# A change to a kernel

A Trainium2 kernel in raw Bass. Each change is traced through the code before it is run; then its result is given, and at the end why.

## The inputs

From the reference program:

~~~python
D_MODEL = 2048
BATCH = 1
SEQ = 256
DEPTH = 2
DEC_BATCH = 8
DEC_SEQ = 4
PAST_LEN = 2048
PAGE_SIZE = 128
N_MIXERS = 2
N_S5_LAYERS = (DEPTH + N_MIXERS - 1) // N_MIXERS
N_LRU_LAYERS = DEPTH // N_MIXERS
S5_GROUP = 16
S5_GROUPS = D_MODEL // S5_GROUP
S5_STATE = 64
S5_DT_MIN = 1e-3
S5_DT_MAX = 1e-1
D_RNN = D_MODEL
LRU_HEADS = 8
LRU_BLOCK = D_RNN // LRU_HEADS
CONV_WIDTH = 4
LRU_C = 8.0
LRU_MIN_RAD = 0.9
LRU_MAX_RAD = 0.999
PEER_HEADS = 8
N_KEYS = 128
N_EXPERTS = N_KEYS * N_KEYS
D_KEY = 256
D_HALF = D_KEY // 2
TOPK = 16
PEER_TOKEN_BLOCK = 128
RMS_EPS = 1e-6
kernel_name = "s5_rglru_peer_hybrid_step"
~~~

The reference program's inputs, by name, type and shape:

~~~text
x_prompt: float32 [1, 256, 2048]
x_sample: float32 [8, 4, 2048]
state_s5_re: float32 [1, 8, 128, 64]
state_s5_im: float32 [1, 8, 128, 64]
state_lru_h: float32 [1, 8, 2048]
state_lru_conv: float32 [1, 8, 3, 2048]
norm_mix: float32 [2, 2048]
norm_ffn: float32 [2, 2048]
norm_final: float32 [2048]
s5_lam_re: float32 [1, 128, 64]
s5_lam_im: float32 [1, 128, 64]
s5_log_dt: float32 [1, 128]
s5_b_re: float32 [1, 128, 64, 16]
s5_b_im: float32 [1, 128, 64, 16]
s5_c_re: float32 [1, 128, 16, 64]
s5_c_im: float32 [1, 128, 16, 64]
s5_d: float32 [1, 2048]
s5_w_glu: float32 [1, 2048, 2048]
s5_b_glu: float32 [1, 2048]
lru_w_in: float32 [1, 2048, 4096]
lru_conv_w: float32 [1, 4, 2048]
lru_conv_b: float32 [1, 2048]
lru_w_a: float32 [1, 8, 256, 256]
lru_b_a: float32 [1, 8, 256]
lru_w_i: float32 [1, 8, 256, 256]
lru_b_i: float32 [1, 8, 256]
lru_lam: float32 [1, 2048]
lru_w_out: float32 [1, 2048, 2048]
peer_w_q: float32 [2, 2048, 2048]
peer_sub_keys: float32 [2, 8, 2, 128, 128]
peer_u: float32 [2, 16384, 2048]
peer_v: float32 [2, 16384, 2048]
~~~

## The kernel

This version passes the check below. Parts that the changes do not touch are left out, as marked.

~~~python
from contextlib import ExitStack
import concourse.bass as bass
from concourse import mybir
F32 = mybir.dt.float32
I32 = mybir.dt.int32
U32 = mybir.dt.uint32
ALU = mybir.AluOpType
ACT = mybir.ActivationFunctionType
AX_X = mybir.AxisListType.X
P = 128
D = 2048
KT = D // P
SEQ = 256
SB, ST = 8, 4
NS = SB * ST
NT = SEQ + NS
TILES = 3
COPIES = P // NS
BANK = 512
GROUP = 4
PI = 3.14159265358979
TWO_PI_LOW = 6.283185
ROUND = 12582912.0
EPS = 1e-6
LOWEST = -3.0e38
# ... lines 26 to 33 stand in the diff
PICKS = HEADS * TOPK
RING = 8
COLS = 2 * PICKS + PICKS // COPIES
ROUNDS_OF = [PICKS // RING, PICKS // RING, PICKS // COPIES // RING]
ROUND_AT = [0, PICKS // RING, 2 * PICKS // RING]
ROUNDS = COLS // RING
V_D, V_BGLU, V_CW, V_CB, V_BA, V_BI, V_LAM, V_N = 0, 1, 2, 6, 7, 8, 9, 10
def token_cols(t):
    return slice(t * P, (t + 1) * P) if t < 2 else slice(SEQ, NT)
class Steps:
    def __init__(self):
        self.base, self.i, self.per, self.n = 0, 0, 0, 0
    def enter(self, i, per):
        self.base, self.i, self.per, self.n = self.base + self.n, i, per, 0
    def leave(self, rounds):
        assert self.n == self.per, (self.n, self.per)
        self.base, self.i, self.per, self.n = self.base + rounds * self.per, 0, 0, 0
# ... lines 51 to 53 left out
def hybrid_step(nc, x, norms, slabs, chan, s5_vec, s5_bc, s5_h0, lru_in, u0, v0, u1, v1,
                y_out, ys_out, s5p_out, s5s_out, lru_out):
    experts_u, experts_v = [u0, u1], [v0, v1]
    with ExitStack() as ctx:
        def sb(name, shape, dt=F32):
            return ctx.enter_context(nc.sbuf_tensor(name, shape, dt))
        def sem(name):
            return ctx.enter_context(nc.semaphore(name))
        X = sb("X", [P, TILES, D])
        HN = sb("HN", [P, TILES, D])
        HT = sb("HT", [P, KT, NT])
        W = sb("W", [P, WRING, D])
        GB = sb("GB", [P, 2, D])
        CH = sb("CH", [P, V_N, KT])
        arena = sb("arena", [P, 22528])
        ident = sb("ident", [P, P])
        repsum = sb("repsum", [P, P])
        iota = sb("iota", [P, SEQ])
        cst = sb("cst", [P, 2])
        ixs = sb("ixs", [P, RING], I32)
        nrm = sb("nrm", [P, 12])
        ps = ctx.enter_context(nc.psum_tensor("ps", [P, 8, BANK], F32))
        hn_flat = HN[:].rearrange("p a b -> p (a b)")
        def view(at, n, base=None):
            return (arena if base is None else base)[:, at:at + n]
# ... lines 79 to 82 left out
        BC = view(8320, 1024).rearrange("p (h c n) -> p h c n", h=2, c=4)
        BX = view(9344, 256).rearrange("p (c n) -> p c n", c=2)
        BT = view(9600, 256).rearrange("p (c n) -> p c n", c=2)
        CN = view(9856, 256).rearrange("p (h n) -> p h n", h=2)
        DD = view(10112, 256).rearrange("p (h n) -> p h n", h=2)
        BS = view(10368, 512).rearrange("p (h c q b t) -> p h c q b t", h=2, c=2, q=QK, b=SB)
        BSF = view(10368, 512).rearrange("p (h c n) -> p h c n", h=2, c=2)
        SF = view(10880, 128).rearrange("p (c q) -> p c q", c=2)
        PT = view(11008, 512).rearrange("p (n m) -> p n m", n=4)
        UX = view(11520, QK * NT).rearrange("p (q n) -> p q n", q=QK)
        PRD = view(12672, 1024).rearrange("p (q t) -> p q t", q=QK)
        COS = view(13696, 2048).rearrange("p (h q t) -> p h q t", h=2, q=QK)
# ... lines 95 to 104 stand in the diff
        XBS = view(9216 + KT * (SEQ + 3), KT * SB * 7).rearrange("p (k b n) -> p k b n", k=KT, b=SB)
        TH = view(9216, KT * NT).rearrange("p (k n) -> p k n", k=KT)
        RA = view(14256, KT * NT).rearrange("p (k n) -> p k n", k=KT)
        IG = hn_flat[:, 0:KT * NT].rearrange("p (k n) -> p k n", k=KT)
        LIN = view(18864, 512)
        LCONV = view(18864, 384).rearrange("p (k b n) -> p k b n", k=KT, b=SB)
        LH0 = view(18864 + 384, 128).rearrange("p (k b) -> p k b", k=KT)
# ... lines 112 to 117 stand in the diff
        REPQ = view(4608, D)
        SC = view(6656, D)
        SCW = view(8704, D)
        OH = view(10752, D)
# ... lines 122 to 127 left out
        ABF = view(14080, 256)
# ... lines 129 to 132 left out
        ring = view(0, RING * D).rearrange("p (r d) -> p r d", r=RING)
        ACC = view(18432, D)
        GI = view(20480, 384).bitcast(I32)
        GG = view(20864, 384)
# ... lines 137 to 143 stand in the diff
        gain_in = sem("gain_in")
        consts = sem("consts")
        slab_in = [sem(f"slab_in{r}") for r in range(WRING)]
        slab_done = sem("slab_done")
        bank_read = sem("bank_read")
        norm_sq, norm_v, norm_rt, norm_h = sem("norm_sq"), sem("norm_v"), sem("norm_rt"), sem("norm_h")
        norm_tp, norm_ht = sem("norm_tp"), sem("norm_ht")
        glu_out = sem("glu_out")
# ... lines 152 to 158 stand in the diff
        s5_tab, s5_p, s5_y, s5_yg = sem("s5_tab"), sem("s5_p"), sem("s5_y"), sem("s5_yg")
        s5_sf, s5_zero, stores = sem("s5_sf"), sem("s5_zero"), sem("stores")
        y_stored, top_go, pool_go = sem("y_stored"), sem("top_go"), sem("pool_go")
        lru_pad, lru_xb, lru_xc, lru_st = sem("lru_pad"), sem("lru_xb"), sem("lru_xc"), sem("lru_st")
        gate_mm, gate_ev, lru_sp, lru_a = sem("gate_mm"), sem("gate_ev"), sem("lru_sp"), sem("lru_a")
        lru_th, lru_v, lru_rt, lru_y = sem("lru_th"), sem("lru_v"), sem("lru_rt"), sem("lru_y")
        lru_hs = sem("lru_hs")
        key_rep, key_mm, key_sc, tile_top = sem("key_rep"), sem("key_mm"), sem("key_sc"), sem("tile_top")
        soft_in, soft_exp, picks_ready = sem("soft_in"), sem("soft_exp"), sem("picks_ready")
        row_in = [sem(f"row_in{r}") for r in range(RING)]
        row_used, index_set, gather_go = sem("row_used"), sem("index_set"), sem("gather_go")
        dots, act_g, peer_acc, peer_sum, peer_x = sem("dots"), sem("act_g"), sem("peer_acc"), sem("peer_sum"), sem("peer_x")
        block = ctx.enter_context(nc.Block())
# ... lines 172 to 180 stand in the diff
                    sp.dma_start(W[:, r, :], slabs[bass.ds(g * WRING + r, 1)].rearrange("a p n -> p (a n)")).then_inc(slab_in[r], 16)
            for n in range(SLABS // WRING * WRING, SLABS):
                sp.wait_ge(slab_done, n - WRING + 1)
                sp.dma_start(W[:, n % WRING, :], slabs[n]).then_inc(slab_in[n % WRING], 16)
            for t in range(2):
                sp.wait_ge(norm_h, 12 + t + 1)
                sp.dma_start(y_out[t], HN[:, t, :]).then_inc(y_stored, 16)
            sp.wait_ge(norm_h, 15)
            sp.dma_start(ys_out, HN[0:NS, 2, :]).then_inc(y_stored, 16)
            sp.wait_ge(y_stored, 16 * 3)
        @block.gpsimd
        def _(pool):
            st = Steps()
            for n in range(2):
# ... lines 195 to 204 stand in the diff
                                    pattern=[[-1, P]], channel_multiplier=1).then_inc(consts, 1)
            for c in range(-COPIES + 1, COPIES):
                nc.gpsimd.affine_select(out=repsum[:], in_=repsum[:], compare_op=ALU.not_equal, fill=1.0,
                                        base=-NS * c, pattern=[[-1, P]], channel_multiplier=1).then_inc(pstep, 1)
# ... lines 209 to 223 stand in the diff
                t = [PT[:, n, :].rearrange("p (q n) -> p q n", q=QK) for n in range(4)]
                for n, (c, e) in enumerate([(0, 0), (1, 1), (0, 1), (1, 0)]):
# ... lines 226 to 235 stand in the diff
                s = [S0[:, c, bass.ds(k * QK, QK), :] for c in range(2)]
                t = [PT[:, n, 0:QK * SB].rearrange("p (q b) -> p q b", q=QK) for n in range(4)]
                for step in range(ST):
                    for n, (c, e) in enumerate([(0, 0), (1, 1), (0, 1), (1, 0)]):
                        ins = nc.gpsimd.tensor_tensor(t[n], a[c], s[e], ALU.mult)
# ... lines 241 to 247 left out
                    ins = nc.gpsimd.tensor_tensor(s[1], s[1], t[2], ALU.add)
                    if step < ST - 1:
                        ins.then_inc(pstep, 1)
                        pool.wait_ge(pstep, st.next())
                        pool.sem_inc(pool_go, 1)
                ins.then_inc(s5_bsd, 1)
                pool.wait_ge(s5_bsd, k + 1)
                pool.sem_inc(pool_go, 1)
                for c in range(2):
# ... lines 257 to 272 stand in the diff
            pool.wait_ge(stores, 32)
            pool.sem_inc(s5_zero, 1)
            def gathers(layer):
                for n in ((2, 3) if layer == 0 else (4,)):
                    pool.wait_ge(norm_h, 3 * (n - 1))
# ... lines 278 to 300 left out
        def _(pe):
# ... lines 302 to 314 left out
            def product(slab, n0, groups, rhs):
                with pe.Fori(0, groups) as g:
                    for r in range(GROUP):
                        slot = (slab + r) % WRING
                        pe.wait_ge(slab_in[slot], g * 16 + 16 * ((slab + r) // WRING + 1))
                        pe.wait_ge(bank_read, g * GROUP + (n0 + r + 1))
                        for k in range(KT):
                            mm = nc.tensor.matmul(ps[:, r % 2, 0:NT], W[:, slot, P * k:P * (k + 1)], rhs[:, k, :],
                                                  start=(k == 0), stop=(k == KT - 1))
                        mm.then_inc(slab_done, 1)
            def mixer_out(o, src, rep):
                for t in range(TILES):
                    if t == 2:
                        pe.wait_ge(mix_rep, o + 1)
                    for g in range(GROUP):
                        n = 12 * o + 4 * t + g
                        if n >= 2:
                            pe.wait_ge(mix_x, n - 1)
                        for e in range(4):
                            k = 4 * g + e
                            part = src[:, k, t * P:(t + 1) * P] if t < 2 else rep[:, P * k:P * (k + 1)]
                            mm = nc.tensor.transpose(ps[:, 2 + n % 2, P * e:P * (e + 1)], part, ident[:])
                        mm.then_inc(mix_tp, 1)
            def scores(layer):
                slab = (SLAB_KEY0, SLAB_KEY1)[layer]
                slot = slab % WRING
                pe.wait_ge(slab_in[slot], 16 * (slab // WRING + 1))
                pe.wait_ge(bank_read, (16 if layer == 0 else 80) + 16 + 2)
                for t in range(TILES):
# ... lines 344 to 347 left out
                    for j in range(LISTS):
                        q = QT[:, j, t * P:(t + 1) * P] if t < 2 else REPQ[:, P * j:P * (j + 1)]
                        mm = nc.tensor.matmul(ps[:, 4 + j // 4, P * (j % 4):P * (j % 4 + 1)], q,
# ... lines 351 to 411 left out
            pe.wait_ge(norm_ht, 24)
            product(SLAB_Q0, 16, 4, HT)
            scores(0)
# ... lines 415 to 423 stand in the diff
                for b in range(8):
                    n = 8 * s + b
# ... lines 426 to 428 left out
                    for e in range(2):
                        at = P * (2 * b + e)
                        mm = nc.tensor.matmul(ps[:, n % 2, 0:NT], W[:, slot, at:at + P], XC[:, 2 * head + e, :],
                                              start=(e == 0), stop=(e == 1))
# ... lines 433 to 438 stand in the diff
            mixer_out(1, OT1, REP1)
            norm_transposes(3)
            pe.wait_ge(norm_ht, 48)
            product(SLAB_Q1, 80, 4, HT)
# ... lines 443 to 445 left out
        def _(act):
            act.dma_start(CH[:].rearrange("p v k -> p (v k)"), chan).then_inc(small_in, 16)
            act.dma_start(vecs, s5_vec).then_inc(s5_in, 16)
            act.dma_start(S0[:].rearrange("p c q b -> p (c q b)"), s5_h0).then_inc(s5_in, 16)
# ... lines 450 to 480 stand in the diff
            lrdt = par[12][:, 0:64]
            act.wait_ge(s5_in, 32)
            A(dte, dt, ACT.Exp).then_inc(s5_pa, 1)
            act.wait_ge(s5_pv, 1)
            A(tnh, lrdt, ACT.Tanh, scale=0.5).then_inc(s5_pa, 1)
            act.wait_ge(consts, 2)
            act.wait_ge(s5_pv, 2)
            A(s1, phi[:, 0:64], ACT.Sin, scale=TWO_PI_LOW).then_inc(s5_pa, 1)
            A(sh, phi[:, 0:64], ACT.Sin, scale=TWO_PI_LOW / 2).then_inc(s5_pa, 1)
# ... lines 490 to 504 stand in the diff
                A(COS[:, slot], PRD, ACT.Sin, scale=-TWO_PI_LOW, bias=cst[:, 0:1]).then_inc(s5_tab, 1)
            def gelu_y(k):
# ... lines 507 to 544 stand in the diff
                    act.wait_ge(slab_done, g * GROUP + (SLAB_GLU + r + 1))
                    act.wait_ge(glu_out, g * GROUP + (r + 1))
                    A(SIG[:, r, :], ps[:, r % 2, 0:NT], ACT.Sigmoid,
                      bias=CH[:, V_BGLU, bass.ds(g * GROUP + r, 1)]).then_inc(bank_read, 1)
# ... lines 549 to 555 stand in the diff
                        act.wait_ge(slab_done, g * GROUP + (slab + r + 1))
                        A(dst[:, bass.ds(g * GROUP + r, 1), :].rearrange("p a n -> p (a n)"), ps[:, r % 2, 0:NT],
                          ACT.Copy).then_inc(bank_read, 1)
            def peer(layer):
                act.wait_ge(s5_zero, layer + 1)
# ... lines 561 to 563 left out
                for t in range(TILES):
                    act.wait_ge(key_mm, 3 * layer + t + 1)
                    if t > 0:
                        act.wait_ge(tile_top, 3 * layer + t)
                    A(SC, ps[:, 4:8, :].rearrange("p b n -> p (b n)"), ACT.Copy).then_inc(key_sc, 1)
                    act.wait_ge(soft_in, 3 * layer + t + 1)
                    A(GE2, GE, ACT.Exp).then_inc(soft_exp, 1)
                act.wait_ge(dots, layer + 1)
# ... lines 572 to 596 stand in the diff
                    head, gate, jt = 2 * s + b // 4, b // 2 % 2, b % 2
                    ch = 2 * head + jt
                    act.wait_ge(gate_mm, n + 1)
                    A((RA, IG)[gate][:, ch, :], ps[:, n % 2, 0:NT], ACT.Sigmoid,
                      bias=CH[:, (V_BA, V_BI)[gate], ch:ch + 1]).then_inc(gate_ev, 1)
            act.wait_ge(lru_sp, 5)
            act.wait_ge(gate_ev, 32)
            act.wait_ge(lru_st, 1)
# ... lines 605 to 622 stand in the diff
            st = Steps()
            dve.sem_inc(row_used, RING)
            dve.sem_inc(glu_out, GROUP)
            def settle(ins):
                ins.then_inc(vstep, 1)
                dve.wait_ge(vstep, st.next())
# ... lines 629 to 652 stand in the diff
            phi, lrdt = par[10], par[12][:, 0:64]
            e1, den, nr, t1, t2, dec, trn, t3 = (par[n][:, 0:64] for n in range(13, 21))
            V.memset(UX, 0.0)
            V.memset(phi, 0.0).then_inc(vstep, 1)
# ... lines 657 to 682 left out
            V.tensor_tensor(fr, fr, t1, ALU.add)
            settle(V.tensor_tensor(fi, fi, t2, ALU.subtract))
            V.tensor_tensor(fr, fr, den, ALU.mult)
# ... lines 686 to 697 stand in the diff
                im = ps[:, 2:4, :].rearrange("p b (q t) -> p (b q) t", q=2)
                cos, sin = COS[:, h], SIN[:, h]
                V.tensor_tensor(M[0], re, cos, ALU.mult)
                V.tensor_tensor(M[1], im, sin, ALU.mult)
                V.tensor_tensor(M[2], im, cos, ALU.mult)
                V.tensor_tensor(M[3], re, sin, ALU.mult).then_inc(s5_bur, 1)
                dve.wait_ge(s5_bur, k + 1)
                V.tensor_tensor(M[0], M[0], M[1], ALU.add)
                settle(V.tensor_tensor(M[2], M[2], M[3], ALU.subtract))
                for src, dst in ((M[0], M[1]), (M[2], M[3])):
                    for q in range(QK):
# ... lines 709 to 734 stand in the diff
                for r in range(GROUP):
                    dve.wait_ge(bank_read, g * GROUP + (r + 3))
# ... lines 737 to 745 stand in the diff
                vs, ws, bs, ix = lists(values, n, w), lists(work, n, w), lists(best, n, TOPK), lists(index, n, TOPK)
                for j in range(n):
                    ins = V.max(bs[j][:, 0:8], vs[j])
                settle_all(ins)
                for j in range(n):
                    V.max_index(ix[j][:, 0:8], bs[j][:, 0:8], vs[j])
                    ins = V.match_replace(ws[j], bs[j][:, 0:8], vs[j], LOWEST)
                settle_all(ins)
                for j in range(n):
                    ins = V.max(bs[j][:, 8:16], ws[j])
                settle_all(ins)
                for j in range(n):
                    ins = V.max_index(ix[j][:, 8:16], bs[j][:, 8:16], ws[j])
# ... lines 759 to 795 left out
            def peer(layer):
# ... lines 797 to 824 left out
                for t in range(TILES):
                    to = X[:, t, :] if t < 2 else ACC
                    with dve.Fori(0, ROUNDS_OF[t]) as i:
                        first = base + ROUND_AT[t]
                        for r in range(RING):
                            dve.wait_ge(row_in[r], i * 16 + 16 * (first + 1))
# ... lines 831 to 843 stand in the diff
            dve.wait_ge(lru_sp, 4)
            settle(V.tensor_scalar(LS[4], LS[2], -1.0, None, ALU.add))
# ... lines 846 to 852 left out
            settle(V.tensor_tensor(LS[3], LS[3], LS[4], ALU.add))
            V.tensor_scalar(LS[5], LS[3], 8.0, None, ALU.mult)
# ... lines 855 to 861 stand in the diff
                op = XC[:, bass.ds(k, 1), 0:SEQ].rearrange("p a n -> p (a n)")
                os_ = XC[:, bass.ds(k, 1), SEQ:NT].rearrange("p a (b n) -> p (a b) n", b=SB)
                one = bass.ds(k, 1)
# ... lines 865 to 870 left out
            V.tensor_copy(LOUT[:, 16:64].rearrange("p (k n) -> p k n", k=KT), XBP[:, :, SEQ:SEQ + 3])
            V.tensor_copy(LOUT[:, 192:576].rearrange("p (k b n) -> p k b n", k=KT, b=SB), XBS[:, :, :, 4:7]).then_inc(lru_st, 1)
            dve.sem_inc(lru_xc, 1)
# ... lines 874 to 882 stand in the diff
            with dve.Fori(0, KT) as k:
                one = bass.ds(k, 1)
                V.tensor_tensor_scan(XC[:, one, 0:SEQ].rearrange("p a n -> p (a n)"),
# ... lines 886 to 891 left out
            for n in range(ST):
                settle(V.tensor_tensor(LT, ra_s[:, :, :, n], prev, ALU.mult))
                settle(V.tensor_tensor(hs_s[:, :, :, n], bx_s[:, :, :, n], LT, ALU.add))
# ... lines 895 to 907 stand in the diff
    from concourse import mybir as _mybir
    from concourse.bass_utils import run_bass_kernel_spmd as _run
    a = {k: np.asarray(v) for k, v in inputs.items()}
    def column_slabs(w):
        n = w.shape[1] // P
        return w.reshape(KT, P, n, P).transpose(2, 1, 0, 3).reshape(n, P, D)
# ... lines 914 to 921 stand in the diff
    chan = np.concatenate([channels(v) for v in (
        a["s5_d"][0], a["s5_b_glu"][0], *a["lru_conv_w"][0], a["lru_conv_b"][0],
        a["lru_b_a"][0].reshape(-1), a["lru_b_i"][0].reshape(-1), a["lru_lam"][0])], axis=1)
# ... lines 925 to 935 left out
    s5_bc = np.stack(bc, axis=2).transpose(1, 0, 2, 3).reshape(KT, P, 4 * P)
# ... lines 937 to 969 left out
~~~

## The check

Each version is built for the chip and then run in the instruction-level simulator with its race detector on. The run must end, and the outputs must be finite and agree with the reference within bounds. A version can fail by a data race, a semaphore race, a deadlock, NaN or inf, wrong values, a read of memory that it has not written, or a refusal by the build. The simulator fills memory that was never written with NaN and refuses most reads of bytes that still belong to an earlier tile. The race detector takes semaphore waits and drains, with what follows from them, as order. Queue order serves between TensorE's matmuls and transposes, except in the row-tile case below; on another engine it does not order a compute instruction's write after an earlier compute instruction's read, whatever the distance. It also counts as data races, when nothing orders them, two engines on one PSUM bank and 32-partition quadrant, reads included; two matmuls from different row tiles of one tiling mode into one bank and quadrant; and two Pool instructions in which different Q7 cores both read or both write the same 16 partitions, the cores being counted from each operand's start partition. A wait on an engine's compute instruction covers its earlier compute instructions. Most reads of SBUF or PSUM bytes last written under another tensor's name are refused, padding included.

## Change 1, to the kernel above

~~~diff
--- before.py
+++ after.py
@@ -26,8 +26,8 @@
 S5_Q = 64
 QK = 4
 QC = 32
-SLAB_GLU, SLAB_Q0, SLAB_KEY0, SLAB_IN = 0, 16, 32, 33
-SLAB_GATE, SLAB_OUT, SLAB_Q1, SLAB_KEY1, SLABS = 65, 69, 85, 101, 102
+SLAB_GLU, SLAB_Q0, SLAB_KEY0, SLAB_XB, SLAB_GATE = 0, 16, 32, 33, 49
+SLAB_IN, SLAB_OUT, SLAB_Q1, SLAB_KEY1, SLABS = 53, 69, 85, 101, 102
 WRING = 4
 HEADS, TOPK, NKEYS = 8, 16, 128
 LISTS = 2 * HEADS
@@ -95,10 +95,11 @@
         SIN = view(15744, 2048).rearrange("p (h q t) -> p h q t", h=2, q=QK)
         M = [view(17792 + 1024 * n, 1024).rearrange("p (q t) -> p q t", q=QK) for n in range(4)]
         PR = [hn_flat[:, 1024 * n:1024 * (n + 1)].rearrange("p (q t) -> p q t", q=QK) for n in range(4)]
+        PRY = hn_flat[:, 4096:5120].rearrange("p (q t) -> p q t", q=QK)
         vecs = view(21888, 192)
         SIG = view(17792, 4 * NT).rearrange("p (n m) -> p n m", n=4)
-        OT0 = hn_flat[:, 0:KT * NT].rearrange("p (k n) -> p k n", k=KT)
-        REP0 = view(12672, D)
+        OT0 = view(13056, KT * NT).rearrange("p (k n) -> p k n", k=KT)
+        REP0 = view(18944, D)
         GT = view(0, KT * NT).rearrange("p (k n) -> p k n", k=KT)
         XC = view(4608, KT * NT).rearrange("p (k n) -> p k n", k=KT)
         XBP = view(9216, KT * (SEQ + 3)).rearrange("p (k n) -> p k n", k=KT)
@@ -112,6 +113,7 @@
         LOUT = view(19376, 576)
         LT = view(19952, 128).rearrange("p (k b) -> p k b", k=KT)
         LS = [view(20080 + 16 * n, 16) for n in range(8)]
+        LV = view(20208, KT // 2 * NT).rearrange("p (k n) -> p k n", k=KT // 2)
         OT1 = XC
         REP1 = view(14256, D)
         QT = view(0, KT * NT).rearrange("p (k n) -> p k n", k=KT)
@@ -137,7 +139,7 @@
         AV = view(21248, 384)
         WG = view(21632, 384)
         A8 = view(22016, RING)
-        x_in = sem("x_in")
+        x_in = [sem(f"x_in{t}") for t in range(TILES)]
         small_in = sem("small_in")
         s5_in = sem("s5_in")
         lru_in_sem = sem("lru_in_sem")
@@ -152,7 +154,7 @@
         mix_rep, mix_tp, mix_x = sem("mix_rep"), sem("mix_tp"), sem("mix_x")
         vstep, pstep, astep = sem("vstep"), sem("pstep"), sem("astep")
         s5_pa, s5_pv = sem("s5_pa"), sem("s5_pv")
-        s5_bc_in = [sem("s5_bc_in0"), sem("s5_bc_in1")]
+        s5_b_in, s5_c_in = [sem("s5_b_in0"), sem("s5_b_in1")], [sem("s5_c_in0"), sem("s5_c_in1")]
         s5_bx, s5_bt, s5_btc, s5_ux = sem("s5_bx"), sem("s5_bt"), sem("s5_btc"), sem("s5_ux")
         s5_cn, s5_dd, s5_bu, s5_bur = sem("s5_cn"), sem("s5_dd"), sem("s5_bu"), sem("s5_bur")
         s5_bsc, s5_bsd, s5_prod, s5_f = sem("s5_bsc"), sem("s5_bsd"), sem("s5_prod"), sem("s5_f")
@@ -172,9 +174,22 @@
         @block.sync
         def _(sp):
             for t in range(TILES):
-                sp.dma_start(X[:, t, :], x[t]).then_inc(x_in, 16)
+                sp.dma_start(X[:, t, :], x[t]).then_inc(x_in[t], 16)
+            def s5_bc_tile(i, h, first):
+                k = 2 * i + h
+                for part, slot_in, used in ((0, s5_b_in, s5_bx), (1, s5_c_in, s5_y)):
+                    if not first:
+                        sp.wait_ge(used, k - 1)
+                    sp.dma_start(BC[:, h, 2 * part:2 * part + 2, :].rearrange("p c n -> p (c n)"),
+                                 s5_bc[bass.ds(k, 1), :, 2 * P * part:2 * P * (part + 1)].rearrange("a p n -> p (a n)")
+                                 ).then_inc(slot_in[h], 16)
+            for h in range(2):
+                s5_bc_tile(0, h, True)
             for r in range(WRING):
                 sp.dma_start(W[:, r, :], slabs[r]).then_inc(slab_in[r], 16)
+            with sp.Fori(1, KT // 2) as i:
+                for h in range(2):
+                    s5_bc_tile(i, h, False)
             with sp.Fori(1, SLABS // WRING) as g:
                 for r in range(WRING):
                     sp.wait_ge(slab_done, g * WRING + (r - WRING + 1))
@@ -195,10 +210,11 @@
                 pool.dma_start(GB[:, n, :], norms[n:n + 1, :].partition_broadcast(P)).then_inc(gain_in, 16)
             nc.gpsimd.memset(ident[:], 0.0).then_inc(pstep, 1)
             nc.gpsimd.memset(repsum[:], 0.0).then_inc(pstep, 1)
-            nc.gpsimd.memset(cst[:], PI / 2).then_inc(pstep, 1)
+            nc.gpsimd.memset(cst[:, 0:1], PI / 2).then_inc(pstep, 1)
+            nc.gpsimd.memset(cst[:, 1:2], ROUND).then_inc(pstep, 1)
             nc.gpsimd.iota(iota[:], [[1, SEQ]], base=0, channel_multiplier=0,
                            allow_small_or_imprecise_dtypes=True).then_inc(pstep, 1)
-            for _ in range(3):
+            for _ in range(4):
                 st.next()
             pool.wait_ge(pstep, st.next())
             nc.gpsimd.affine_select(out=ident[:], in_=ident[:], compare_op=ALU.not_equal, fill=1.0, base=0,
@@ -209,15 +225,12 @@
                 pool.wait_ge(pstep, st.next())
             pool.sem_inc(consts, 1)
             abr, abi, fr, fi = par[0], par[1], par[2], par[3]
-            def s5_tile(i, h, first):
+            def diagonal(i, h):
+                nc.gpsimd.tensor_tensor(DD[:, h, :], ident[:], CH[:, V_D, bass.ds(2 * i + h, 1)].to_broadcast([P, P]),
+                                        ALU.mult).then_inc(s5_dd, 1)
+            def discrete_b(i, h, first):
                 k = 2 * i + h
-                if not first:
-                    pool.wait_ge(s5_y, k - 1)
-                pool.dma_start(BC[:, h, :, :].rearrange("p c n -> p (c n)"),
-                               s5_bc[bass.ds(k, 1)].rearrange("a p n -> p (a n)")).then_inc(s5_bc_in[h], 16)
-                nc.gpsimd.tensor_tensor(DD[:, h, :], ident[:], CH[:, V_D, bass.ds(k, 1)].to_broadcast([P, P]),
-                                        ALU.mult).then_inc(s5_dd, 1)
-                pool.wait_ge(s5_bc_in[h], (i + 1) * 16)
+                pool.wait_ge(s5_b_in[h], (i + 1) * 16)
                 pool.sem_inc(pool_go, 1)
                 b = [BC[:, h, c, :].rearrange("p (q n) -> p q n", q=QK) for c in range(2)]
                 f = [w[:, bass.ds(k * QK, QK)].unsqueeze(2).to_broadcast([P, QK, QC]) for w in (fr, fi)]
@@ -226,10 +239,13 @@
                     ins = nc.gpsimd.tensor_tensor(t[n], b[c], f[e], ALU.mult)
                 ins.then_inc(pstep, 1)
                 pool.wait_ge(pstep, st.next())
-                pool.wait_ge(s5_bt, k)
+                if not first:
+                    pool.wait_ge(s5_bt, k)
                 nc.gpsimd.tensor_tensor(BX[:, 0, :], PT[:, 0, :], PT[:, 1, :], ALU.subtract)
                 nc.gpsimd.tensor_tensor(BX[:, 1, :], PT[:, 2, :], PT[:, 3, :], ALU.add).then_inc(s5_bx, 1)
                 pool.wait_ge(s5_bx, k + 1)
+            def sample_states(i, h):
+                k = 2 * i + h
                 pool.wait_ge(s5_bsc, k + 1)
                 pool.sem_inc(pool_go, 1)
                 a = [w[:, bass.ds(k * QK, QK)].unsqueeze(2).to_broadcast([P, QK, SB]) for w in (abr, abi)]
@@ -257,16 +273,30 @@
                     ins = nc.gpsimd.tensor_copy(SSO[:, c, bass.ds(k * QK, QK), :], s[c])
                 ins.then_inc(pstep, 1)
                 pool.wait_ge(pstep, st.next())
+            def s5_tile(i, h, first=False, last=False):
+                nxt = (i, 1) if h == 0 else (i + 1, 0)
+                if not last:
+                    discrete_b(*nxt, False)
+                sample_states(i, h)
+                if not last:
+                    if not first:
+                        pool.wait_ge(s5_y, 2 * i + h)
+                        pool.sem_inc(pool_go, 1)
+                    diagonal(*nxt)
             pool.wait_ge(small_in, 16)
             pool.wait_ge(s5_pv, 3)
+            diagonal(0, 0)
+            discrete_b(0, 0, True)
             per_tile = 1 + 3 * ST
-            for h in range(2):
-                s5_tile(0, h, True)
-            with pool.Fori(1, KT // 2) as i:
-                st.enter(i - 1, 2 * per_tile + 0)
-                for h in range(2):
-                    s5_tile(i, h, False)
-            st.leave(KT // 2 - 1)
+            s5_tile(0, 0, True)
+            s5_tile(0, 1)
+            with pool.Fori(1, KT // 2 - 1) as i:
+                st.enter(i - 1, 2 * per_tile)
+                s5_tile(i, 0)
+                s5_tile(i, 1)
+            st.leave(KT // 2 - 2)
+            s5_tile(KT // 2 - 1, 0)
+            s5_tile(KT // 2 - 1, 1, last=True)
             pool.dma_start(s5s_out, SSO[:].rearrange("p c q b -> p (c q b)")).then_inc(stores, 16)
             pool.wait_ge(s5_sf, 1)
             pool.dma_start(s5p_out, SF[:].rearrange("p c q -> p (c q)")).then_inc(stores, 16)
@@ -415,9 +445,9 @@
             sample_sum(0)
             norm_transposes(2)
             pe.wait_ge(norm_ht, 36)
-            product(SLAB_IN, 32, 8, HT)
+            product(SLAB_XB, 32, 4, HT)
             pe.wait_ge(lru_xc, 1)
-            pe.wait_ge(bank_read, 64 + 2)
+            pe.wait_ge(bank_read, 48 + 2)
             for s in range(4):
                 slot = (SLAB_GATE + s) % WRING
                 pe.wait_ge(slab_in[slot], 16 * ((SLAB_GATE + s) // WRING + 1))
@@ -433,6 +463,7 @@
                     mm.then_inc(gate_mm, 1)
                 pe.drain().then_inc(slab_done, 1)
             pe.wait_ge(gate_ev, 32)
+            product(SLAB_IN, 48, 4, HT)
             pe.wait_ge(lru_y, 1)
             product(SLAB_OUT, 64, 4, GT)
             pe.wait_ge(bank_read, 80 + 2)
@@ -450,31 +481,44 @@
             act.sem_inc(bank_read, 2)
             A = nc.scalar.activation
             ast = Steps()
+            def norm_tile(j, t):
+                layer = j // 2 - 1
+                if j == 0:
+                    act.wait_ge(x_in[t], 16)
+                elif j % 2:
+                    act.wait_ge(mix_x, 12 * (j // 2) + 4 * (t + 1))
+                elif t < 2:
+                    act.wait_ge(row_used, RING * ((2 * layer + 1) * ROUNDS + ROUND_AT[t + 1]) + RING)
+                else:
+                    act.wait_ge(peer_x, layer + 1)
+                A(HN[:, t, :], X[:, t, :], ACT.Square, accum_out=nrm[:, t:t + 1]).then_inc(norm_sq, 1)
+                act.wait_ge(norm_v, 6 * j + 2 * t + 1)
+                A(nrm[:, 6 + t:7 + t], nrm[:, 3 + t:4 + t], ACT.Sqrt).then_inc(norm_rt, 1)
+            def norm_rows(j, t):
+                w = P if t < 2 else NS
+                for g in range(GROUP):
+                    n = 12 * j + 4 * t + g
+                    act.wait_ge(norm_tp, n + 1)
+                    A(HT[:, 4 * g:4 * g + 4, token_cols(t)],
+                      ps[:, 2 + n % 2, 0:4 * w].rearrange("p (k n) -> p k n", k=4), ACT.Copy).then_inc(norm_ht, 1)
             def norm(j):
-                if j == 0:
-                    act.wait_ge(x_in, 16 * TILES)
-                elif j % 2:
-                    act.wait_ge(mix_x, 12 * (j // 2 + 1))
+                norm_tile(j, 0)
+                norm_tile(j, 1)
+                norm_rows(j, 0)
+                if j % 2:
+                    norm_tile(j, 2)
+                    norm_rows(j, 1)
                 else:
-                    act.wait_ge(peer_x, j // 2)
-                for t in range(TILES):
-                    A(HN[:, t, :], X[:, t, :], ACT.Square, accum_out=nrm[:, t:t + 1]).then_inc(norm_sq, 1)
-                act.wait_ge(norm_v, 2 * j + 1)
-                A(nrm[:, 6:9], nrm[:, 3:6], ACT.Sqrt).then_inc(norm_rt, 1)
-            def norm_rows(j):
-                for t in range(TILES):
-                    w = P if t < 2 else NS
-                    for g in range(GROUP):
-                        n = 12 * j + 4 * t + g
-                        act.wait_ge(norm_tp, n + 1)
-                        A(HT[:, 4 * g:4 * g + 4, token_cols(t)],
-                          ps[:, 2 + n % 2, 0:4 * w].rearrange("p (k n) -> p k n", k=4), ACT.Copy).then_inc(norm_ht, 1)
+                    norm_rows(j, 1)
+                    norm_tile(j, 2)
+                norm_rows(j, 2)
             def replicate(rep, src):
                 return A(rep.rearrange("p (k r n) -> p k r n", k=KT, r=COPIES),
                          src[:, :, SEQ:NT].unsqueeze(2).to_broadcast([P, KT, COPIES, NS]), ACT.Copy)
             def out_rows(o, src, rep):
                 replicate(rep, src).then_inc(mix_rep, 1)
-            norm(0)
+            for t in range(TILES):
+                norm_tile(0, t)
             lr, li, dt = vecs[:, 0:64], vecs[:, 64:128], vecs[:, 128:192]
             dte, tnh, s1, c1, sh, tmp = (par[n][:, 0:64] for n in (4, 5, 6, 7, 8, 9))
             phi, half = par[10], par[11][:, 0:64]
@@ -490,15 +534,17 @@
             A(tmp, phi[:, 0:64], ACT.Abs).then_inc(s5_pa, 1)
             act.wait_ge(s5_pa, 5)
             A(c1, tmp, ACT.Sin, scale=-TWO_PI_LOW, bias=cst[:, 0:1]).then_inc(s5_pa, 1)
-            norm_rows(0)
+            for t in range(TILES):
+                norm_rows(0, t)
             act.wait_ge(norm_ht, 12)
             def turns(k1):
                 for q in range(QK):
-                    ins = A(PRD[:, q, :], iota[:], ACT.Copy, scale=phi[:, bass.ds(k1 * QK + q, 1)])
+                    A(PRD[:, q, :], iota[:], ACT.Copy, scale=phi[:, bass.ds(k1 * QK + q, 1)])
+                    ins = A(PRY[:, q, :], iota[:], ACT.Identity, scale=phi[:, bass.ds(k1 * QK + q, 1)], bias=cst[:, 1:2])
                 ins.then_inc(s5_prod, 1)
             def tables(k1, slot):
                 act.wait_ge(s5_f, k1 + 1)
-                A(SIN[:, slot], PRD, ACT.Sin, scale=TWO_PI_LOW).then_inc(astep, 1)
+                A(SIN[:, slot], PRD, ACT.Sin, scale=-TWO_PI_LOW).then_inc(astep, 1)
                 act.wait_ge(astep, ast.next())
                 A(PRD, PRD, ACT.Abs).then_inc(astep, 1)
                 act.wait_ge(astep, ast.next())
@@ -507,38 +553,52 @@
                 act.wait_ge(s5_y, k + 1)
                 A(YT[:, bass.ds(k, 1), 0:SEQ].rearrange("p a n -> p (a n)"), ps[:, 5, 0:SEQ], ACT.Gelu)
                 A(YT[:, bass.ds(k, 1), SEQ:NT].rearrange("p a n -> p (a n)"), ps[:, 7, 0:NS], ACT.Gelu).then_inc(s5_yg, 1)
-            def s5_tile(i, h, first):
-                k = 2 * i + h
-                act.wait_ge(s5_bu, k)
+            def spread_u(k):
                 for q in range(QK):
                     rows = slice(QC * q, QC * (q + 1))
                     ins = A(UX[rows, q, :], HT[rows, bass.ds(k, 1), :].rearrange("p a n -> p (a n)"), ACT.Copy)
                 ins.then_inc(s5_ux, 1)
-                act.wait_ge(s5_bc_in[h], (i + 1) * 16)
+            def negative_c(i, h):
+                act.wait_ge(s5_c_in[h], (i + 1) * 16)
+                A(CN[:, h, :], BC[:, h, 3, :], ACT.Copy, scale=-1.0).then_inc(s5_cn, 1)
+            def s5_tile(i, h, first=False, last=False, reuse=True):
+                k = 2 * i + h
                 if not first:
-                    act.wait_ge(s5_y, k - 1)
-                A(CN[:, h, :], BC[:, h, 3, :], ACT.Copy, scale=-1.0).then_inc(s5_cn, 1)
+                    act.wait_ge(s5_bu, k)
                 act.wait_ge(s5_bt, k + 1)
                 A(BT[:].rearrange("p c n -> p (c n)"), ps[:, 4, 0:2 * P], ACT.Copy).then_inc(s5_btc, 1)
-                act.wait_ge(s5_tab, k + 1)
-                turns(k + 1)
-                if not (first and h == 0):
-                    act.wait_ge(s5_p, k)
-                tables(k + 1, 1 - h)
+                if not last:
+                    if not first:
+                        act.wait_ge(s5_p, k)
+                    tables(k + 1, 1 - h)
                 act.wait_ge(s5_bu, k + 1)
+                if reuse:
+                    act.wait_ge(s5_y, k - 1)
                 A(BSF[:, h, :, :], ps[:, 6, 0:2 * P].rearrange("p (c n) -> p c n", c=2), ACT.Copy).then_inc(s5_bsc, 1)
-                if not (first and h == 0):
+                if not last:
+                    spread_u(k + 1)
+                    act.wait_ge(s5_tab, k + 2)
+                    turns(k + 2)
+                if not first:
                     gelu_y(k - 1)
+                if not last:
+                    negative_c(*((i, 1) if h == 0 else (i + 1, 0)))
             act.wait_ge(s5_pv, 3)
             turns(0)
+            spread_u(0)
+            negative_c(0, 0)
             tables(0, 0)
-            s5_tile(0, 0, True)
-            s5_tile(0, 1, True)
-            with act.Fori(1, KT // 2) as i:
+            act.wait_ge(s5_tab, 1)
+            turns(1)
+            s5_tile(0, 0, first=True, reuse=False)
+            s5_tile(0, 1, reuse=False)
+            with act.Fori(1, KT // 2 - 1) as i:
                 ast.enter(i - 1, 4)
-                s5_tile(i, 0, False)
-                s5_tile(i, 1, False)
-            ast.leave(KT // 2 - 1)
+                s5_tile(i, 0)
+                s5_tile(i, 1)
+            ast.leave(KT // 2 - 2)
+            s5_tile(KT // 2 - 1, 0)
+            s5_tile(KT // 2 - 1, 1, last=True)
             gelu_y(KT - 1)
             with act.Fori(0, 4) as g:
                 for r in range(GROUP):
@@ -549,7 +609,6 @@
             act.wait_ge(glu_out, GROUP + 16)
             out_rows(0, OT0, REP0)
             norm(1)
-            norm_rows(1)
             def evacuate(slab, groups, dst):
                 with act.Fori(0, groups) as g:
                     for r in range(GROUP):
@@ -572,25 +631,19 @@
                 A(WG[:, 0:COLS], AV[:, 0:COLS], ACT.Gelu).then_inc(act_g, 1)
             peer(0)
             norm(2)
-            norm_rows(2)
-            with act.Fori(0, 4) as g:
-                for r in range(GROUP):
-                    act.wait_ge(slab_done, g * GROUP + (SLAB_IN + r + 1))
-                    A(GT[:, bass.ds(g * GROUP + r, 1), :].rearrange("p a n -> p (a n)"), ps[:, r % 2, 0:NT],
-                      ACT.Gelu).then_inc(bank_read, 1)
-            act.wait_ge(lru_pad, 2)
-            with act.Fori(0, 4) as g:
-                for r in range(GROUP):
-                    act.wait_ge(slab_done, g * GROUP + (SLAB_IN + 16 + r + 1))
-                    A(XBP[:, bass.ds(g * GROUP + r, 1), 3:].rearrange("p a n -> p (a n)"), ps[:, r % 2, 0:SEQ], ACT.Copy)
-                    A(XBS[:, bass.ds(g * GROUP + r, 1), :, 3:].rearrange("p a b n -> p (a b) n"),
-                      ps[:, r % 2, SEQ:NT].rearrange("p (b n) -> p b n", b=SB), ACT.Copy).then_inc(bank_read, 1)
             lam = CH[:, V_LAM, :]
             A(LS[0], lam, ACT.Abs).then_inc(lru_sp, 1)
             act.wait_ge(lru_sp, 1)
             A(LS[1], LS[0], ACT.Exp, scale=-1.0).then_inc(lru_sp, 1)
             act.wait_ge(lru_sp, 3)
             A(LS[3], LS[2], ACT.Ln).then_inc(lru_sp, 1)
+            act.wait_ge(lru_pad, 2)
+            with act.Fori(0, 4) as g:
+                for r in range(GROUP):
+                    act.wait_ge(slab_done, g * GROUP + (SLAB_XB + r + 1))
+                    A(XBP[:, bass.ds(g * GROUP + r, 1), 3:].rearrange("p a n -> p (a n)"), ps[:, r % 2, 0:SEQ], ACT.Copy)
+                    A(XBS[:, bass.ds(g * GROUP + r, 1), :, 3:].rearrange("p a b n -> p (a b) n"),
+                      ps[:, r % 2, SEQ:NT].rearrange("p (b n) -> p b n", b=SB), ACT.Copy).then_inc(bank_read, 1)
             for s in range(4):
                 for b in range(8):
                     n = 8 * s + b
@@ -605,18 +658,26 @@
             for k in range(KT):
                 ins = A(TH[:, k, :], RA[:, k, :], ACT.Tanh, scale=LS[5][:, k:k + 1])
             ins.then_inc(lru_th, 1)
+            def gate_columns(first):
+                with act.Fori(first, first + 2) as g:
+                    for r in range(GROUP):
+                        act.wait_ge(slab_done, g * GROUP + (SLAB_IN + r + 1))
+                        A(GT[:, bass.ds(g * GROUP + r, 1), :].rearrange("p a n -> p (a n)"), ps[:, r % 2, 0:NT],
+                          ACT.Gelu).then_inc(bank_read, 1)
             for k in range(KT):
                 ins = A(RA[:, k, :], RA[:, k, :], ACT.Exp, scale=LS[6][:, k:k + 1])
             ins.then_inc(lru_a, 1)
+            gate_columns(0)
             act.wait_ge(lru_v, 1)
             A(TH, TH, ACT.Sqrt).then_inc(lru_rt, 1)
+            gate_columns(2)
             evacuate(SLAB_OUT, 4, OT1)
             act.wait_ge(bank_read, 82)
             out_rows(1, OT1, REP1)
             norm(3)
-            norm_rows(3)
             peer(1)
-            norm(4)
+            for t in range(TILES):
+                norm_tile(4, t)
         @block.vector
         def _(dve):
             V = nc.vector
@@ -629,24 +690,33 @@
             def settle_all(ins):
                 settle(ins)
                 dve.sem_inc(top_go, 1)
-            def norm(j):
-                dve.wait_ge(norm_sq, 3 * (j + 1))
-                V.tensor_scalar(nrm[:, 3:6], nrm[:, 0:3], 1.0 / D, EPS, ALU.mult, ALU.add).then_inc(norm_v, 1)
-                dve.wait_ge(norm_rt, j + 1)
-                V.reciprocal(nrm[:, 9:12], nrm[:, 6:9]).then_inc(norm_v, 1)
-                dve.wait_ge(norm_v, 2 * j + 2)
-                dve.wait_ge(gain_in, (32, 32, 64, 64, 80)[j])
-                for t in range(TILES):
-                    V.scalar_tensor_tensor(HN[:, t, :], X[:, t, :], nrm[:, 9 + t:10 + t], GB[:, j % 2, :],
-                                           ALU.mult, ALU.mult).then_inc(norm_h, 1)
-            def add_mixer(o):
-                for t in range(TILES):
-                    for g in range(GROUP):
-                        n = 12 * o + 4 * t + g
-                        dve.wait_ge(mix_tp, n + 1)
-                        cols = slice(BANK * g, BANK * (g + 1))
-                        V.tensor_tensor(X[:, t, cols], ps[:, 2 + n % 2, :], X[:, t, cols], ALU.add).then_inc(mix_x, 1)
-            norm(0)
+            def norm_tile(j, t):
+                dve.wait_ge(norm_sq, 3 * j + t + 1)
+                V.tensor_scalar(nrm[:, 3 + t:4 + t], nrm[:, t:t + 1], 1.0 / D, EPS, ALU.mult, ALU.add).then_inc(norm_v, 1)
+                dve.wait_ge(norm_rt, 3 * j + t + 1)
+                V.reciprocal(nrm[:, 9 + t:10 + t], nrm[:, 6 + t:7 + t]).then_inc(norm_v, 1)
+                dve.wait_ge(norm_v, 6 * j + 2 * t + 2)
+                if t == 0:
+                    dve.wait_ge(gain_in, (32, 32, 64, 64, 80)[j])
+                V.scalar_tensor_tensor(HN[:, t, :], X[:, t, :], nrm[:, 9 + t:10 + t], GB[:, j % 2, :],
+                                       ALU.mult, ALU.mult).then_inc(norm_h, 1)
+            def add_mixer(o, t):
+                for g in range(GROUP):
+                    n = 12 * o + 4 * t + g
+                    dve.wait_ge(mix_tp, n + 1)
+                    cols = slice(BANK * g, BANK * (g + 1))
+                    V.tensor_tensor(X[:, t, cols], ps[:, 2 + n % 2, :], X[:, t, cols], ALU.add).then_inc(mix_x, 1)
+            def add_and_norm(o):
+                add_mixer(o, 0)
+                add_mixer(o, 1)
+                dve.wait_ge(mix_x, 12 * o + 8)
+                norm_tile(2 * o + 1, 0)
+                add_mixer(o, 2)
+                norm_tile(2 * o + 1, 1)
+                dve.wait_ge(mix_x, 12 * o + 12)
+                norm_tile(2 * o + 1, 2)
+            for t in range(TILES):
+                norm_tile(0, t)
             lr, li = vecs[:, 0:64], vecs[:, 64:128]
             abr, abi, fr, fi = (par[n][:, 0:64] for n in range(4))
             dte, tnh, s1, c1, sh = (par[n][:, 0:64] for n in (4, 5, 6, 7, 8))
@@ -686,12 +756,11 @@
             V.tensor_tensor(fi, fi, den, ALU.mult).then_inc(s5_pv, 1)
             def fractions(k1):
                 dve.wait_ge(s5_prod, k1 + 1)
-                settle(V.tensor_scalar(M[0], PRD, ROUND, ROUND, ALU.add, ALU.subtract))
-                V.tensor_tensor(PRD, PRD, M[0], ALU.subtract).then_inc(s5_f, 1)
-            def s5_tile(i, h, first):
+                V.scalar_tensor_tensor(PRD, PRY, ROUND, PRD, ALU.subtract, ALU.subtract).then_inc(s5_f, 1)
+            def s5_tile(i, h, first=False, last=False):
                 k = 2 * i + h
-                fractions(k + 1)
-                dve.wait_ge(s5_f, k + 2)
+                if not last:
+                    fractions(k + 1)
                 dve.wait_ge(s5_bu, k + 1)
                 dve.wait_ge(s5_tab, k + 1)
                 re = ps[:, 0:2, :].rearrange("p b (q t) -> p (b q) t", q=2)
@@ -709,26 +778,27 @@
                         ins = V.tensor_tensor_scan(dst[:, q, :], dec[:, bass.ds(k * QK + q, 1)].to_broadcast([P, SEQ]),
                                                    src[:, q, :], 0.0, ALU.mult, ALU.add)
                 settle(ins)
-                if not (first and h == 0):
+                if not first:
                     dve.wait_ge(s5_y, k)
                 V.tensor_tensor(PR[0], cos, M[1], ALU.mult)
                 V.scalar_tensor_tensor(PR[1], sin, -1.0, M[3], ALU.mult, ALU.mult)
                 V.tensor_tensor(PR[2], sin, M[1], ALU.mult)
                 V.tensor_tensor(PR[3], cos, M[3], ALU.mult).then_inc(s5_p, 1)
                 dve.wait_ge(s5_p, k + 1)
-                last = [w[:, :, SEQ - 1:SEQ].rearrange("p q a -> p (q a)") for w in PR]
-                V.tensor_tensor(SF[:, 0, bass.ds(k * QK, QK)], last[0], last[1], ALU.add)
-                V.tensor_tensor(SF[:, 1, bass.ds(k * QK, QK)], last[2], last[3], ALU.add)
+                end = [w[:, :, SEQ - 1:SEQ].rearrange("p q a -> p (q a)") for w in PR]
+                V.tensor_tensor(SF[:, 0, bass.ds(k * QK, QK)], end[0], end[1], ALU.add)
+                V.tensor_tensor(SF[:, 1, bass.ds(k * QK, QK)], end[2], end[3], ALU.add)
             dve.wait_ge(norm_tp, 12)
             fractions(0)
-            dve.wait_ge(s5_f, 1)
-            s5_tile(0, 0, True)
-            s5_tile(0, 1, True)
-            with dve.Fori(1, KT // 2) as i:
-                st.enter(i - 1, 6)
-                s5_tile(i, 0, False)
-                s5_tile(i, 1, False)
-            st.leave(KT // 2 - 1)
+            s5_tile(0, 0, first=True)
+            s5_tile(0, 1)
+            with dve.Fori(1, KT // 2 - 1) as i:
+                st.enter(i - 1, 4)
+                s5_tile(i, 0)
+                s5_tile(i, 1)
+            st.leave(KT // 2 - 2)
+            s5_tile(KT // 2 - 1, 0)
+            s5_tile(KT // 2 - 1, 1, last=True)
             dve.drain().then_inc(s5_sf, 1)
             dve.wait_ge(s5_y, KT)
             with dve.Fori(0, 4) as g:
@@ -737,9 +807,7 @@
                     n = g * GROUP + r
                     V.tensor_tensor(OT0[:, bass.ds(n, 1), :].rearrange("p a n -> p (a n)"), SIG[:, r, :],
                                     YT[:, bass.ds(n, 1), :].rearrange("p a n -> p (a n)"), ALU.mult).then_inc(glu_out, 1)
-            add_mixer(0)
-            dve.wait_ge(mix_x, 12)
-            norm(1)
+            add_and_norm(0)
             def lists(ap, n, w):
                 return [ap[:, w * j:w * (j + 1)] for j in range(n)]
             def top16(values, work, best, index, n, w):
@@ -831,13 +899,16 @@
                             dve.wait_ge(row_used, i * RING + (RING * first + RING + r))
                             V.scalar_tensor_tensor(to, ring[:, r, :], WG[:, bass.ds(i * RING + (ROUND_AT[t] * RING + r), 1)],
                                                    to, ALU.mult, ALU.add).then_inc(row_used, 1)
+                    if t == 1:
+                        for n in range(2):
+                            norm_tile(2 * layer + 2, n)
                 dve.wait_ge(row_used, RING * (base + ROUNDS) + RING)
                 dve.sem_inc(peer_acc, 1)
                 dve.wait_ge(peer_sum, layer + 1)
                 V.tensor_tensor(X[:, 2, :], ps[:, 4:8, :].rearrange("p b n -> p (b n)"), X[:, 2, :], ALU.add).then_inc(peer_x, 1)
                 dve.wait_ge(peer_x, layer + 1)
+                norm_tile(2 * layer + 2, 2)
             peer(0)
-            norm(2)
             lam = CH[:, V_LAM, :]
             dve.wait_ge(lru_sp, 2)
             V.tensor_scalar(LS[2], LS[1], 1.0, None, ALU.add).then_inc(lru_sp, 1)
@@ -855,7 +926,7 @@
             V.tensor_scalar(LS[6], LS[3], -8.0, None, ALU.mult).then_inc(lru_sp, 1)
             cw = [CH[:, V_CW + n, :] for n in range(4)]
             with dve.Fori(0, KT) as k:
-                dve.wait_ge(bank_read, k + (48 + 3))
+                dve.wait_ge(bank_read, k + (32 + 3))
                 st.enter(k, 4)
                 xp = XBP[:, bass.ds(k, 1), :].rearrange("p a n -> p (a n)")
                 xs = XBS[:, bass.ds(k, 1), :, :].rearrange("p a b n -> p (a b) n")
@@ -874,9 +945,14 @@
             dve.wait_ge(gate_ev, 32)
             V.tensor_tensor(IG, IG, XC, ALU.mult)
             dve.wait_ge(lru_th, 1)
-            settle(V.tensor_scalar(HT[:], TH, 1.0, None, ALU.add))
-            settle(V.reciprocal(HT[:], HT[:]))
-            V.scalar_tensor_tensor(TH, TH, 2.0, HT[:], ALU.mult, ALU.mult).then_inc(lru_v, 1)
+            for half in range(2):
+                th = TH[:, KT // 2 * half:KT // 2 * (half + 1), :]
+                settle(V.tensor_scalar(LV, th, 1.0, None, ALU.add))
+                settle(V.reciprocal(LV, LV))
+                ins = V.scalar_tensor_tensor(th, th, 2.0, LV, ALU.mult, ALU.mult)
+                if half == 0:
+                    settle(ins)
+            ins.then_inc(lru_v, 1)
             dve.wait_ge(lru_rt, 1)
             settle(V.tensor_tensor(IG, IG, TH, ALU.mult))
             dve.wait_ge(lru_a, 1)
@@ -895,13 +971,12 @@
                 prev = hs_s[:, :, :, n]
             V.tensor_copy(LOUT[:, 0:16], XC[:, :, SEQ - 1])
             V.tensor_copy(LOUT[:, 64:192].rearrange("p (k b) -> p k b", k=KT), prev).then_inc(lru_hs, 1)
+            dve.wait_ge(bank_read, 64 + 2)
+            dve.wait_ge(lru_hs, 1)
             V.tensor_tensor(GT, GT, XC, ALU.mult).then_inc(lru_y, 1)
             dve.wait_ge(bank_read, 82)
-            add_mixer(1)
-            dve.wait_ge(mix_x, 24)
-            norm(3)
+            add_and_norm(1)
             peer(1)
-            norm(4)
 def kernel(**inputs):
     import numpy as np
     import concourse.bacc as _bacc
@@ -914,8 +989,9 @@
     gates = np.stack([a["lru_w_a"][0], a["lru_w_i"][0]]).reshape(2, 4, 2, 2, P, 2, P)
     keys = a["peer_sub_keys"].reshape(2, LISTS, NKEYS, P).transpose(0, 3, 1, 2).reshape(2, P, D)
     slabs = np.concatenate([
-        column_slabs(a["s5_w_glu"][0]), column_slabs(a["peer_w_q"][0]), keys[0:1], column_slabs(a["lru_w_in"][0]),
-        gates.transpose(1, 4, 2, 0, 5, 3, 6).reshape(4, P, D), column_slabs(a["lru_w_out"][0]),
+        column_slabs(a["s5_w_glu"][0]), column_slabs(a["peer_w_q"][0]), keys[0:1],
+        column_slabs(a["lru_w_in"][0][:, D:]), gates.transpose(1, 4, 2, 0, 5, 3, 6).reshape(4, P, D),
+        column_slabs(a["lru_w_in"][0][:, :D]), column_slabs(a["lru_w_out"][0]),
         column_slabs(a["peer_w_q"][1]), keys[1:2]])
     def channels(v):
         return v.reshape(KT, P).T
~~~

### Trace

1. The hunks in order, without judgement.
- Slab constants: XB at 33 to 48, gates at 49 to 52, gate columns at 53 to 68.
- Views: new PRY (hn_flat 4096..5120); OT0 moves to arena 13056..17664, REP0 to 18944..20992; new LV at 20208..22512.
- Semaphores: `x_in` per tile, `s5_b_in` and `s5_c_in` per half.
- SP now loads BC in two parts.
- Pool: a second cst column holding ROUND; the S5 tile splits into `diagonal`, `discrete_b`, `sample_states`, pipelined by one tile.
- PE: order XB, gates, gate columns.
- ACT: norms per tile; the S5 tile is reordered; LRU softplus moves early; `gate_columns` comes in two halves.
- DVE: norms per tile; `add_and_norm` interleaves the mixer add with the norm; fractions become one instruction; LV replaces HT as scratch; two more waits before the GT product.
- Host: slab order.

2. Constants. Memsets of ident, repsum, two cst columns and iota make five pstep increments; four `st.next()` and one wait reach five. `act.wait_ge(consts, 2)` precedes the first read of cst. Closed.

3. Is the fraction's sign right? PRY = round(i*phi) + ROUND, so `scalar_tensor_tensor(PRD, PRY, ROUND, PRD, subtract, subtract)` gives round minus product, the negated fraction. The Sin scale became `-TWO_PI_LOW`, and the cosine uses Abs. A half-integer is representable at these sizes, so rounding the product cannot push the fraction past 0.5. The sign agrees.

4. BC. For k=2 the B part waits `s5_bx >= 1`, raised after Pool read tile 0's B from the same half; for k=15 it waits 14. The C part waits `s5_y >= k-1`, after tile k-2's output. Each semaphore has one load outstanding between its waits. Closed.

5. Pool. Tile 0 runs discrete_b(1), which waits `s5_bt >= 1`, then sample_states(0). PT is free after `pool.wait_ge(s5_bx, k + 1)`. DD for k+1 is written after `s5_y >= k`, when tile k-1 has read that half. The count of 1 + 3*ST per tile still holds, because each tile has one discrete_b and one sample_states. Closed.

6. ACT and DVE over S5. `turns(k + 2)` waits `s5_tab >= k + 2`, so PRD's reads are over; PRY's reader finished before `s5_f`, which tables waited for. Tile 14 runs turns(16) on phi columns 64..67; the old tile 15 also ran turns(16). DVE settles twice a tile, four a trip, matching `st.enter(i - 1, 4)`. M[0] is rewritten only after the scans settle. In a middle tile, k=6, fractions(7) needs s5_prod 8, made by ACT in tile 5; tables(7) needs s5_p 6 from DVE tile 5. No cycle appears among the printed waits. The PE S5 lines are left out.

7. Does OT0 at 13056 run over live tables? It covers part of PRD, COS and most of SIN. DVE's last table reads are covered by `dve.wait_ge(s5_p, k + 1)`; ACT's last PRD writes precede its SIG activation, whose bank_read DVE waits for. OT0 ends at 17664, below SIG at 17792; SIG ends at 18944, where REP0 begins. Closed.

8. LRU counts. PE runs slabs 33..48 with bank_read base 32, DVE waits k+35, and gates wait 50. Gate drains bring slab_done to 53; `gate_columns(0)` waits 54 first and `gate_columns(2)` ends at 69. Bank_read then reaches 66, which DVE waits for before the GT product. LV ends at 22512 of 22528, and `settle` separates each of its uses. HT stays intact for the later PE product. The host puts columns D.. first. Closed.

9. Peer norms. For layer 0 tile 0, ACT waits row_used 8*(34+16)+8 = 408: COLS = 2*128+32 parameterically gives ROUNDS, of 16+16+4 = 36, so the figure is corrected to 8*(36+16)+8 = 424. That is every tile 0 accumulation, as row_used starts at RING. DVE calls norm_tile for tiles 0 and 1 after the t=1 loop; ACT supplies norm_sq independently. Closed.

10. Mixer and norm on banks 2 and 3. PE writes mixer group n with `ps[:, 2 + n % 2, ...]`, waiting `mix_x >= n - 1`. For o=0 the last groups are n=10 (bank 2, after mix_x 9) and n=11 (bank 3, after mix_x 10). PE therefore leaves mixer_out knowing only that mix_x reached 10: DVE's reads of n=10 and n=11 may remain.
   The next PE work on these banks is norm_transposes(1), whose groups 12 and 13 fall in banks 2 and 3, as ACT's `ps[:, 2 + n % 2, 0:4 * w]` shows.

11. What kept them apart before? The removed DVE lines ran all of add_mixer(0), then `dve.wait_ge(mix_x, 12)`, then norm(1). Every norm_h past 3 implied mix_x 12.
   Now `add_and_norm` does add_mixer(o, 0), add_mixer(o, 1), waits mix_x 8, then `norm_tile(2 * o + 1, 0)`, which raises norm_h to 4, and only then add_mixer(o, 2), reading groups 8..11. So norm_h 4 implies mix_x 8 only.

12. On which value can norm_transposes wait? Its lines are left out, but ACT constrains them: in norm(1), `norm_rows(j, 0)` waits norm_tp 13..16 before `norm_tile(j, 2)` produces norm_sq 6. If PE needed norm_h 6 before tile 0's transposes, DVE would wait for norm_sq 6, ACT for norm_tp and PE for norm_h: a hang. With a per-tile wait, norm_h 4 frees tile 0.

13. Per-tile case: norm_ht was 12 after norm 0, so a two-deep norm_ht guard does not hold groups 12 and 13. PE may write bank 2 while DVE's `V.tensor_tensor(X[:, t, cols], ps[:, 2 + n % 2, :], ...)` reads group 10, and bank 3 against group 11. Queue order on PE says nothing about DVE. The Trainium skill's PSUM page makes a PE write with a VectorE access on one bank and quadrant a collision. Only a mix_x wait inside the hidden function could close it; the old program did not need one, since norm_h carried it. The same shape recurs for o=1.

14. Weighing. S5, LRU and peer close on printed lines. The mixer-to-norm handover lost the edge from DVE's last two bank reads to PE's first norm transposes, and no printed line restores it. A whole-norm wait would hang instead, which is the less likely alternative. The forecast is a data race on PSUM banks 2 and 3, tempered by the hidden wait list.

Verdict before the run: it fails with a data race (chance of passing: 27 in 100).

### Result

The version failed with a data race.

~~~text
PsumBankConflict: PSUM bank conflict (core 0): DVE READ(ps) and the earlier PE WRITE(ps) both use PSUM bank 2, partitions 0-31, and nothing orders them: the earlier instruction is PE instruction #900 and engine DVE is only synchronized with PE instructions through #892.
Prior Instruction I-1768 :  PE Matmult out=[dt.float32@ps_set+1408:[[4096, 128], [1, 128]]] in=[dt.float32@ident_set:[[128, 128], [1, 128]], dt.float32@HN_set+384:[[6144, 128], [1, 128]]] start_tensor_calc=True stop_tensor_calc=True is_transpose=True tile_size=(128, 128) tile_position=(0, 0)  update:S[norm_tp]++1
Current Instruction I-4277 : DVE TensorTensor wait:S[mix_tp]>=11 out=[dt.float32@X_set+5120:[[6144, 128], [1, 512]]] in=[dt.float32@ps_set+1024:[[4096, 128], [1, 512]], dt.float32@X_set+5120:[[6144, 128], [1, 512]]] op=AluOpType.add  update:S[mix_x]++1
~~~

## Trying a fix

Step 13 found it: the DVE add waiting mix_tp 11 is group 10 on bank 2; PE #900, reading HN_set+384, closes norm group 12 there, ordered after nothing beyond #892. PE can learn mix_x 12 (24 for o=1) from a wait ending mixer_out, which supplies both and keeps the interleaving.

~~~diff
--- before.py
+++ after.py
@@ -366,4 +366,5 @@
                             mm = nc.tensor.transpose(ps[:, 2 + n % 2, P * e:P * (e + 1)], part, ident[:])
                         mm.then_inc(mix_tp, 1)
+                pe.wait_ge(mix_x, 12 * o + 12)
             def scores(layer):
                 slab = (SLAB_KEY0, SLAB_KEY1)[layer]
~~~

The wait holds the next norm's transposes until DVE has finished reading groups 10 and 11, and 22 and 23. DVE reaches those adds after norm_tile for tile 0, which needs only ACT and the earlier adds; ACT asks for norm_tp later, so no cycle forms. No semaphore total changes. The remaining risk is a second fault hidden behind this one, in the LRU or peer parts or in left-out lines; the printed counts there close. Chance of passing: 79 in 100.

The patched version passed the check.

The run confirms that the wait in `mixer_out` clears the race without a deadlock; the patched version was not run on a chip. The patch cures the fault. PE's next norm transposes no longer overlap DVE's adds of groups 10 and 11, though group 12 needs only mix_x 11. Moving DVE's tile 0 norm after `add_mixer(o, 2)` would also do, at the interleave's cost.

In the cause, "ordered after nothing beyond #892" misreads the message: it is DVE that is "only synchronized with PE instructions through #892". That `norm_transposes(1)` follows `mixer_out(0)` directly rests on left-out lines.

## Why change 1 failed

Before the change, all of `add_mixer(0)` and `dve.wait_ge(mix_x, 12)` came before norm(1), so any norm_h of that norm carried the end of DVE's bank reads to PE.

A chip can be harmed: the Trainium skill's PSUM page makes a TensorE write and a VectorE read on one bank and quadrant at the same time an error with wrong data, and group 10 may also be overwritten unread. The rule comes from the message and that page.

The trace in hindsight. The forecast was right, and steps 10 to 13 decided it. Step 13 is false in "Only a mix_x wait inside the hidden function could close it": the patched version closes it with a mix_x wait in the printed `mixer_out`. A wait for norm_h 5 would too, because `norm_tile(2 * o + 1, 1)` follows `add_mixer(o, 2)` on DVE and would not hang ACT. Step 12 tests only norm_h 6 and a per-tile wait, so the left-out `norm_transposes` was partly guessed; the result settles that tile 0 is freed early. Step 5's "each tile has one discrete_b" fails for tile 15, which has none; the prologue's `discrete_b(0, 0, True)` balances the total. The message does not show group 11 on bank 3 or the repeat for o=1; the count `12 * o + 12` covers both.

To carry over. When a per-stage wait is split so that a later stage starts per tile, check whether the old whole-stage wait also ordered one engine's last accesses to a shared buffer, here DVE's reads of two PSUM banks, before another engine's next conflicting accesses to it.
